# A change to a kernel

A Trainium2 kernel in raw Bass. Each change is traced through the code before it is run; then its result is given, and at the end why.

## The inputs

From the reference program:

~~~python
D_MODEL = 1024
BATCH = 1
SEQ = 256
DEPTH = 2
GRID_W = 64
N_Q_HEADS = 8
N_KV_HEADS = 2
HEAD_DIM = 64
Q_BLOCK = 128
ROPE_THETA = 10000.0
ATTN_WIDTH = N_Q_HEADS * HEAD_DIM
KV_WIDTH = N_KV_HEADS * HEAD_DIM
SGU_GROUPS = 8
SGU_WIDTH = 512
SGU_GROUP_DIM = SGU_WIDTH // SGU_GROUPS
SGU_CHUNK = 128
Q_END = ATTN_WIDTH
K_END = Q_END + KV_WIDTH
V_END = K_END + KV_WIDTH
Z_END = V_END + 2 * SGU_WIDTH
GA_END = Z_END + D_MODEL
IN_COLS = GA_END + D_MODEL
N_EXPERTS = 64
TOP_K = 8
N_GROUPS = 8
TOPK_GROUPS = 4
EXPERT_FF = 256
SHARED_FF = 256
ROUTED_SCALE = 2.5
MOE_BLOCK = 128
ALPHA = (2 * DEPTH) ** 0.25
BETA = (8 * DEPTH) ** -0.25
CTX_LEN = 256
N_MIXERS = 2
N_ATT = (DEPTH + 1) // 2
N_RWKV = DEPTH // 2
ATT_Q_HEADS = D_MODEL // HEAD_DIM
ATT_KV_HEADS = ATT_Q_HEADS // 4
ATT_GROUP = ATT_Q_HEADS // ATT_KV_HEADS
WINDOW = 128
BLOCK = 128
ROPE_BASE = 10000.0
RWKV_HEADS = D_MODEL // HEAD_DIM
DECAY_LORA = 64
ICLR_LORA = 64
GATE_LORA = 128
D_FF = 4 * D_MODEL
def setup_inputs(seed=0):
    out = dict(first_inputs(seed))
    for name, value in second_inputs(seed + 1).items():
        if name != "x":
            out[name + "_2"] = value
    return out
def setup_inputs(seed=0):
    import zlib
    import numpy as np
    out = dict(_drawn_inputs(seed))
    spreads = {}
    factors = {'q_scale': 8.0,
     'k_scale': 8.0,
     'sgu_ln_g': 8.0,
     'sgu_ln_b': 8.0,
     'b_spatial': 8.0,
     'w_branch_a': 2.785,
     'att_q_gain_2': 8.0,
     'att_k_gain_2': 8.0,
     'att_sink_2': 8.0,
     'rwkv_w1_2': 5.009,
     'rwkv_w2_2': 4.826,
     'rwkv_gn_g_2': 2.769,
     'rwkv_gn_b_2': 28.036}
    for name, (base, spread) in spreads.items():
        noise = np.random.default_rng([zlib.crc32(name.encode()), seed]).standard_normal(out[name].shape)
        drawn = base * np.exp(spread * noise) if base else spread * noise
        out[name] = jnp.asarray(drawn.astype(out[name].dtype))
    for name, factor in factors.items():
        out[name] = (out[name] * factor).astype(out[name].dtype)
    return out
~~~

## The kernel

This version passes the check below. Parts that the changes do not touch are left out, as marked.

~~~python
import math
from contextlib import ExitStack
import numpy as np
import concourse.bass as bass
from concourse import mybir
from concourse.alu_op_type import AluOpType as ALU
ACT = mybir.ActivationFunctionType
F32 = mybir.dt.float32
F32R = mybir.dt.float32r
AX = mybir.AxisListType.X
ALPHA = 4.0 ** 0.25
NRING = 5
# ... lines 13 to 18 left out
class Values:
# ... lines 20 to 23 left out
    def last(self, *keys):
# ... lines 25 to 27 left out
        self.sem, self.at, self.n = sem, at, 0
    def __call__(self, key=None, by=1):
# ... lines 30 to 37 left out
class Banks:
    def __init__(self, tiles):
        self.tiles, self.of = tiles, {}
        self.restart()
    def restart(self):
        self.freed, self.turn, self.among = [() for _ in self.tiles], 0, range(8)
    def take(self, key, *freed):
        i = self.among[self.turn % len(self.among)]
        self.turn += 1
        return self.hold(i, key, *freed)
    def hold(self, i, key, *freed):
        old, self.freed[i], self.of[key] = self.freed[i], freed, self.tiles[i]
        return self.tiles[i], old
class Slots:
    def __init__(self, tiles, places, landed):
        self.places, self.tiles, self.landed, self.of, self.at = places, tiles, landed, {}, {}
# ... lines 54 to 56 left out
    def take(self, key, used):
        i = self.turn % self.size
        self.turn = i + 1
        old, self.used[i], self.of[key], self.at[key] = self.used[i], used, self.tiles[i], self.places[i]
        return i, self.tiles[i], old
# ... lines 62 to 73 left out
    def act(self, out, in_, func, key=None, bias=0.0, scale=1.0, accum=None):
        more = {} if accum is None else {"accum_out": accum}
        self.e.wait_ge(*self.done.now())
        self.e.activation(out, in_, func, bias=bias, scale=scale, **more).then_inc(*self.done(key))
    def cp(self, out, in_, key=None):
        self.act(out, in_, ACT.Copy, key)
    def fma(self, out, in_, scale, bias, key=None):
        self.act(out, in_, ACT.Identity, key, bias=bias, scale=scale)
# ... lines 82 to 84 left out
    def tt(self, out, a, b, op, key=None):
        self.e.wait_ge(*self.done.now())
        self.e.tensor_tensor(out, a, b, op).then_inc(*self.done(key))
    def stt(self, out, a, s, b, op0, op1, key=None):
        self.e.wait_ge(*self.done.now())
        self.e.scalar_tensor_tensor(out, a, s, b, op0, op1).then_inc(*self.done(key))
    def ts(self, out, a, s1, s2, op0, op1, key=None):
        more = (s1, None, op0) if op1 is None else (s1, s2, op0, op1)
        self.e.wait_ge(*self.done.now())
        self.e.tensor_scalar(out, a, *more).then_inc(*self.done(key))
    def fma(self, out, in_, scale, bias, key=None):
        self.ts(out, in_, scale, bias, ALU.mult, ALU.add, key)
    def red(self, out, a, op, key=None):
        self.e.wait_ge(*self.done.now())
        self.e.tensor_reduce(out, a, AX, op).then_inc(*self.done(key))
    def rcp(self, out, a, key=None):
        self.e.wait_ge(*self.done.now())
        self.e.reciprocal(out, a).then_inc(*self.done(key))
    def cp(self, out, a, key=None):
        self.e.wait_ge(*self.done.now())
        self.e.tensor_copy(out, a).then_inc(*self.done(key))
    def ms(self, out, value, key=None):
        self.e.wait_ge(*self.done.now())
        self.e.memset(out, value).then_inc(*self.done(key))
    def top8(self, out, a, key=None):
        self.e.wait_ge(*self.done.now())
        self.e.max(out, a).then_inc(*self.done(key))
    def drop8(self, out, vals, a, imm, key=None):
        self.e.wait_ge(*self.done.now())
        self.e.match_replace(out, vals, a, imm).then_inc(*self.done(key))
    def bns(self, out, a, key=None):
        self.e.wait_ge(*self.done.now())
        self.e.bn_stats(out, a).then_inc(*self.done(key))
    def bna(self, out, a, key=None):
        self.e.wait_ge(*self.done.now())
        self.e.bn_aggr(out, a).then_inc(*self.done(key))
    def scan(self, out, a, b, key=None):
# ... lines 122 to 129 left out
def group(pe, out, pairs, start=True, stop=True):
    ins = None
    for i, (a, b) in enumerate(pairs):
        ins = pe.matmul(out, a, b, start=start and i == 0, stop=stop and i == len(pairs) - 1)
    return ins
def program(nc, D, out):
    ctx = ExitStack()
    with ctx:
        def sb(name, n):
            return ctx.enter_context(nc.sbuf_tensor(name, [128, n], F32))
        at = Values()
# ... lines 141 to 144 left out
        with nc.sbuf_tensor("rounded", [128, NROUND], F32R) as rounded:
            pass
        arena = sb("arena", ARENA + NRING * 2048)
        XS = sb("XS", 2048)
        ident = sb("ident", 128)
# ... lines 150 to 164 left out
        psum = Banks([ctx.enter_context(nc.psum_tensor(f"ps{i}", [128, 512], F32)) for i in range(8)])
# ... lines 166 to 168 left out
        made = signal("pe_made")
# ... lines 170 to 177 left out
        tiles = [arena[:, o:o + 2048] for o in place]
# ... lines 179 to 197 left out
        def load(sp, key, used, src, parts=None, also=()):
            i, tile, old = weights.take(key, [used, *also])
# ... lines 200 to 204 left out
            dst = tile[:, 0:src.shape[1]] if parts is None else tile.rearrange("p (a b) -> p a b", a=parts)
            sp.dma_start(dst, src).then_inc(*weights.landed[i](key, 16))
        def freed(pe, old):
            for key in old:
                pe.wait_ge(*at[key])
# ... lines 210 to 224 left out
        def mods(blk, l, *vs):
            return at.last(*[("mod", blk, l, v, 3) for v in vs])
# ... lines 227 to 230 left out
        def pe_pump(pe):
            def opens(n, blk, l, v, q):
                w = weights.of["ada", n].rearrange("p (k c) -> p k c", k=8)
                b, old = psum.take(("ada rows", n), ("ada stage", n))
# ... lines 235 to 241 left out
            def closes(n, blk, l, v, q):
                st = stage[:, n % 2 * 256:n % 2 * 256 + 256]
                b, old = psum.take(("ada turned", n), ("ada out", n))
# ... lines 245 to 248 left out
                else:
                    pe.wait_ge(*at["ident"])
                    for c in range(2):
                        ins = pe.transpose(b[:, c * 128:c * 128 + 128], st[:, c * 128:c * 128 + 128], ident[:, :])
                ins.then_inc(*made(("ada turned", n)))
            return Pump(opens, closes)
        def dve_pump(dve):
            do = VectorSteps(dve, formed)
            def opens(n, blk, l, v, q):
                if n > 1:
                    dve.wait_ge(*at["ada turned", n - 2])
                dve.wait_ge(*at["ada rows", n])
                do.cp(stage[:, n % 2 * 256:n % 2 * 256 + 256], psum.of["ada rows", n][:, 0:256], ("ada stage", n))
            def closes(n, blk, l, v, q):
                b = psum.of["ada turned", n]
                dve.wait_ge(*at["ada turned", n])
# ... lines 265 to 290 left out
        def turned_pe(pe, l, which):
            xk = XS[:, :].rearrange("p (t d k) -> p t k d", t=2, k=8)
            for k2 in range(4):
                b, old = psum.take(("turned", l, which, k2), ("turned out", l, which, 2 * k2 + 1))
                freed(pe, old)
                for kk in range(2):
                    for t in range(2):
                        c = kk * 256 + t * 128
                        ins = pe.transpose(b[:, c:c + 128], xk[:, t, 2 * k2 + kk, :], ident[:, :])
                ins.then_inc(*made(("turned", l, which, k2)))
        def turned_out(eng, do, mine, dst, l, which):
            o = l * 32 + which * 16
            for k in range(8):
                if k // 2 % 2 != mine:
                    continue
                if k % 2 == 0:
                    eng.wait_ge(*at["turned", l, which, k // 2])
                do.fma(dst[:, k * 256:k * 256 + 256], psum.of["turned", l, which, k // 2][:, k % 2 * 256:k % 2 * 256 + 256],
                       mod1[:, o + 8 + k:o + 9 + k], mod1[:, o + k:o + k + 1], ("turned out", l, which, k))
        def turned_done(eng, l, which):
            eng.wait_ge(*at["turned out", l, which, 5])
            eng.wait_ge(*at["turned out", l, which, 7])
# ... lines 313 to 332 left out
        def rope_dve(dve, do, key, src, tmp, nt, nh, gain, cs, sn, swap):
            ss = small[:, 64:64 + nt * nh].rearrange("p (t h) -> p t h", t=nt)
            do.tt(tmp, src, src, ALU.mult)
# ... lines 336 to 338 left out
            do.tt(src, src, bc(ss, 3, 64), ALU.mult)
            do.tt(src, src, bc(gain, 1, nt), ALU.mult)
            for t in range(2):
                s_, t_ = src[:, t], tmp[:, t]
# ... lines 343 to 397 left out
        def attend_pe(pe, pump, H):
            name = H.name
            psum.among = range(6)
            for what, h, g in H.order():
                if what == "scores":
                    nk = 256 * H.spans[h]
                    for t in range(2):
                        b, old = psum.take((name, "s", h, t), (name, "p", h, t))
# ... lines 406 to 408 left out
                        if masked:
                            o = 128 - 128 * t
                            ins = pe.matmul(b[:, o:o + 128], ident[:, :], H.mask[:, t, o:o + 128], start=False, stop=True)
# ... lines 412 to 415 left out
                elif what == "turn":
                    b, old = psum.take((name, "turned", h, g), (name, "turned out", h, g))
                    freed(pe, old)
                    pe.wait_ge(*at[name, "p", h, 1])
                    for c in range(2):
                        for t in range(2):
                            o, kc = c * 256 + t * 128, (2 * g + c) * 128
                            ins = pe.transpose(b[:, o:o + 128], H.weights_of(h, t)[:, kc:kc + 128], ident[:, :])
                    ins.then_inc(*made((name, "turned", h, g)))
                elif what == "values":
# ... lines 426 to 430 left out
                    pe.wait_ge(*at[name, "turned out", h, g])
# ... lines 432 to 438 left out
                elif what == "back":
                    for i in range(2):
                        b, old = psum.take((name, "back", h, i), (name, "back out", h, i))
# ... lines 442 to 444 left out
                        for a in range(2):
                            for t in range(2):
                                o = (2 * i + a) * 128
                                ins = pe.transpose(b[:, a * 256 + t * 128:a * 256 + t * 128 + 128],
                                                   H.O[:, h, t, o:o + 128], ident[:, :])
                        ins.then_inc(*made((name, "back", h, i)))
            psum.among = range(8)
        def attend_out(eng, do, mine, H, what, h, g):
            name = H.name
            if what == "turn":
                ti, before = H.buffer(h, g)
                if ti == mine:
                    if before:
                        eng.wait_ge(*at[name, "values", *before])
                    eng.wait_ge(*at[name, "turned", h, g])
                    do.cp(H.PT[:, ti * 512:ti * 512 + 512], psum.of[name, "turned", h, g][:, 0:512],
                          (name, "turned out", h, g))
# ... lines 462 to 465 left out
        def attend_dve(dve, pump, H):
            do, name = VectorSteps(dve, formed), H.name
            for what, h, g in H.order():
                two = slice(2 * h, 2 * h + 2)
                all_ = slice(16 * h, 16 * h + 16)
# ... lines 471 to 499 left out
        def attend_act(act, H):
            do, name = ScalarSteps(act, acted), H.name
            for what, h, g in H.order():
                if what == "scores":
                    act.wait_ge(*at[name, "max", h])
                    if h > 3:
                        act.wait_ge(*at[name, "turned", h - 4, H.spans[h - 4] - 1])
# ... lines 507 to 510 left out
                elif what == "sinks":
                    all_ = slice(16 * h, 16 * h + 16)
# ... lines 513 to 515 left out
        def ended(eng, name, *others):
            for other in others:
                eng.wait_ge(*at["end", name, other])
# ... lines 519 to 521 left out
        class MixerMemory:
            def __init__(self):
                (self.hT, self.PQ, self.PQt, self.Z, self.GS, self.qT, self.kT, self.oaT, self.obT, self.yT,
# ... lines 525 to 529 left out
                self.Zv = self.Z.rearrange("p (t n) -> p t n", t=2)
# ... lines 531 to 541 left out
        M = MixerMemory()
# ... lines 543 to 548 left out
        def mixer_pool(pool, l):
# ... lines 550 to 554 left out
            for dst, src in ((M.gain, D["qk_gain"][l].partition_broadcast(128)), (M.tabs, D["rope1"]),
# ... lines 556 to 559 left out
                pool.dma_start(dst, src).then_inc(*tables["mixer"](("mixer", l), 16) if dst is M.ws else tables["mixer"](None, 16))
# ... lines 561 to 579 left out
        def mixer_pe(pe, pump, l):
            pump.until(0, l, 0, 1)
            pe.wait_ge(*at["ident"])
# ... lines 583 to 585 left out
            for i in range(7):
                w = weights.of["w_in", l, i].rearrange("p (k c) -> p k c", k=8)
                pe.wait_ge(*at["w_in", l, i])
                for t in range(2):
                    b, old = psum.take(("pz", l, i, t), ("pz out", l, i, t))
# ... lines 591 to 593 left out
            for i in range(7, 15):
                w = weights.of["w_in", l, i].rearrange("p (k c) -> p k c", k=8)
                pe.wait_ge(*at["w_in", l, i])
                for c in range(2):
                    b, old = psum.take(("gates", l, i, c), ("gates out", l, i, c))
# ... lines 599 to 604 left out
            for a in range(3):
                b, old = psum.take(("qkT", l, a), ("qkT out", l, a))
                freed(pe, old)
                for s in range(2):
                    for t in range(2):
                        if a < 2:
                            src = M.q4[:, t, 4 * a + 2 * s:4 * a + 2 * s + 2, :].rearrange("p h d -> p (h d)")
                        else:
                            src = M.TM[:, t * 256 + s * 128:t * 256 + s * 128 + 128]
                        ins = pe.transpose(b[:, s * 256 + t * 128:s * 256 + t * 128 + 128], src, ident[:, :])
# ... lines 615 to 620 left out
            for gg in range(2):
                b, old = psum.take(("sgu", l, gg), ("sgu out", l, gg))
# ... lines 623 to 629 left out
            for a in range(2):
                b, old = psum.take(("obT", l, a), ("obT out", l, a))
                freed(pe, old)
                for s in range(2):
                    for t in range(2):
                        ins = pe.transpose(b[:, s * 256 + t * 128:s * 256 + t * 128 + 128],
                                           M.Zv[:, t, (2 * a + s) * 128:(2 * a + s) * 128 + 128], ident[:, :])
# ... lines 637 to 641 left out
            for hf in range(2):
# ... lines 643 to 646 left out
                for c in range(4):
                    mt = hf * 4 + c
                    b, old = psum.take(("y", l, mt), ("y out", l, mt))
# ... lines 650 to 655 left out
            for i in range(4):
                w = weights.of["w_out", l, i].rearrange("p (k c) -> p k c", k=8)
                pe.wait_ge(*at["w_out", l, i])
                for t in range(2):
                    b, old = psum.take(("mixed", l, i, t), ("mixed out", l, i, t))
# ... lines 661 to 691 left out
        def mixer_dve(dve, pump, l):
# ... lines 693 to 701 left out
            def pairs(v):
                if len(v.shape) == 3:
                    w_ = v.rearrange("p h (j e) -> p h j e", e=2)
                    return w_[:, :, :, 0], w_[:, :, :, 1]
                w_ = v.rearrange("p (j e) -> p j e", e=2)
                return w_[:, :, 0], w_[:, :, 1]
            dve.wait_ge(*at["mixer", l])
            rope_dve(dve, do, ("mixer", l), M.q4, M.t4, 2, 10, M.g3, M.tb[:, 0], M.tb[:, 1], pairs)
# ... lines 710 to 757 left out
            do.stt(M.Z, XS[:, :], ALPHA, M.Z, ALU.mult, ALU.add)
            ln_dve(dve, do, ("mixer", l), M.Z, M.lg, M.lb, XS[:, :])
# ... lines 760 to 829 left out
        def moe_pe(pe, pump, l):
# ... lines 831 to 863 left out
            def down(wd, first, last):
                wv = wd.rearrange("p (j d) -> p j d", j=2)
                for t in range(2):
                    for nh in range(2):
                        for j in range(2):
                            ins = pe.matmul(psum.tiles[ACC + t * 2 + nh][:, :],
                                            E.HX[:, 512 + j * 256 + t * 128:512 + j * 256 + t * 128 + 128],
                                            wv[:, j, nh * 512:nh * 512 + 512], start=first and j == 0, stop=last and j == 1)
# ... lines 872 to 885 left out
            for p, new, Q, ks, n in rounds(l):
# ... lines 887 to 892 left out
                if p >= 0:
                    pe.wait_ge(*at["hp", l, p])
                    for j in range(2):
                        ins = pe.transpose(b[:, j * 128:j * 128 + 128], E.HP[:, j * 128:j * 128 + 128], ident[:, :])
# ... lines 897 to 899 left out
                if new is not None:
                    pe.wait_ge(*at["chosen", l, new // 2])
                    for t in range(2):
                        c = t * 256 + new % 2 * 128
                        ins = pe.transpose(b[:, 256 + t * 128:384 + t * 128], E.SelW[new // 2 % 2][:, c:c + 128], ident[:, :])
                ins.then_inc(*made(("turned back", l, p)))
# ... lines 906 to 948 left out
                def block():
                    for e in (2 * new, 2 * new + 1):
# ... lines 951 to 954 left out
                        b, old = psum.hold(3, ("over turned", l, e), ("over hw", l, e))
# ... lines 956 to 959 left out
                        with pe.If(full):
# ... lines 961 to 964 left out
                            for t in range(2):
                                pe.wait_ge(*at["over h", l, e, t])
                                for j in range(2):
                                    ins = pe.transpose(b[:, j * 256 + t * 128:j * 256 + t * 128 + 128],
                                                       E.HA[:, 512 + t * 256 + j * 128:640 + t * 256 + j * 128], ident[:, :])
                            ins.then_inc(*over_pe(("over turned", l, e)))
# ... lines 971 to 1033 left out
        def moe_dve(dve, pump, l):
# ... lines 1035 to 1048 left out
            for t in range(2):
# ... lines 1050 to 1053 left out
                e64 = slice(t * 64, t * 64 + 64)
# ... lines 1055 to 1111 left out
            for p, new, Q, ks, n in rounds(l):
                if p >= 0:
                    dve.wait_ge(*at["turned back", l, p])
                    do.cp(E.HTT, psum.tiles[p % 2][:, 0:256], ("htt", l, p))
                if new is not None:
                    b1 = psum.tiles[p % 2]
                    dve.wait_ge(*at["turned back", l, p])
                    do.red(E.ws[new % 2], b1[:, 256:512], ALU.add)
                    do.ts(E.ST[new % 2], b1[:, 256:512], 0.0, None, ALU.not_equal, None, ("st out", l, new))
                if p >= 0:
                    for nh in range(2):
                        y = slice(nh * 512, nh * 512 + 512)
# ... lines 1124 to 1133 left out
                def block():
                    more = VectorSteps(dve, over_dve)
                    for e in (2 * new, 2 * new + 1):
# ... lines 1137 to 1140 left out
                        dve.wait_ge(*at["over turned", l, e])
                        more.cp(E.HX[:, 512:1024], psum.of["over turned", l, e][:, :], ("over hw", l, e))
# ... lines 1143 to 1157 left out
        def norm_pe(pe, key, s, sq, *waits):
            b, old = psum.take((key, "squares", s), (key, "root", s))
# ... lines 1160 to 1206 left out
        def mlp_pe(pe, pump, l, nseg):
# ... lines 1208 to 1213 left out
            for i in range(16):
                w = weights.of["mlp1", l, i].rearrange("p (k c) -> p k c", k=8)
                pe.wait_ge(*at["mlp1", l, i])
                for c in range(2):
                    b, old = psum.take(("h1", l, 2 * i + c), ("relu", l, 2 * i + c))
# ... lines 1219 to 1221 left out
            for mt in range(8):
                b, old = psum.take(("mlp", l, mt), ("mlp added", l, mt))
# ... lines 1224 to 1275 left out
        B = AttentionMemory()
# ... lines 1277 to 1301 left out
        def turning_pe(pe, s, src):
            sv = src.rearrange("p (t n) -> p t n", t=2)
            for k2 in range(4):
                b, old = psum.take(("columns", s, k2), ("columns out", s, k2))
                freed(pe, old)
                for kk in range(2):
                    for t in range(2):
                        k = 2 * k2 + kk
                        ins = pe.transpose(b[:, kk * 256 + t * 128:kk * 256 + t * 128 + 128], sv[:, t, k * 128:k * 128 + 128],
                                           ident[:, :])
                ins.then_inc(*made(("columns", s, k2)))
        def attention_pe(pe, pump):
# ... lines 1314 to 1323 left out
            for i in range(6):
                w = weights.of["wqkv", i].rearrange("p (k c) -> p k c", k=8)
                pe.wait_ge(*at["wqkv", i])
                for t in range(4):
                    b, old = psum.take(("qkv", i, t), ("qkv out", i, t))
# ... lines 1329 to 1332 left out
            for a in range(12):
                b, old = psum.take(("qkT 2", a), ("qkT 2 out", a))
                freed(pe, old)
                for t in range(4):
                    if a < 8:
                        src = B.q4[:, t, 2 * a:2 * a + 2, :].rearrange("p h d -> p (h d)")
                    else:
                        src = B.TM[:, t * 512 + (a - 8) * 128:t * 512 + (a - 8) * 128 + 128]
                    ins = pe.transpose(b[:, t * 128:t * 128 + 128], src, ident[:, :])
# ... lines 1342 to 1348 left out
            for i in range(4):
                w = weights.of["w_o", i].rearrange("p (k c) -> p k c", k=8)
                pe.wait_ge(*at["w_o", i])
                for c in range(2):
                    b, old = psum.take(("attended", 2 * i + c), ("attended out", 2 * i + c))
# ... lines 1354 to 1420 left out
        class ScanMemory:
            def __init__(self):
                r, k_, kk, b_, sg0, sg1, vT, z0, z1, self.cs, self.bo, self.kvec = carve(
                    0, *[2048] * 7, 512, 512, 1088, 128, 8)
                self.base = 7 * 2048 + 1024 + 1088 + 128 + 8
                self.r, self.k, self.kk, self.b, self.vT = (v8(a) for a in (r, k_, kk, b_, vT))
                self.sg = v8(sg0), v8(sg1)
                self.Z = [z.rearrange("p (a v) -> p a v", a=8) for z in (z0, z1)]
# ... lines 1429 to 1432 left out
                self.Y = self.sg
# ... lines 1434 to 1439 left out
        R = ScanMemory()
        class ScanBuffers:
            def __init__(self, d):
                (AR, BK, GB, GK, GL0, GL1, Xn, Xt, Y, BN, KN, VN, C, Ep, pc) = carve(
                    R.base + d * 9240, *[1024] * 4, *[512] * 9, 520, 16)
                self.AR, self.BK, self.GB, self.GK = (
                    a.rearrange("p (a e t) -> p a e t", a=8, e=2) for a in (AR, BK, GB, GK))
                self.GL = [v8(GL0), v8(GL1)]
                self.Xn, self.Xt, self.Y, self.BN, self.KN, self.VN, self.C = (v8(a) for a in (Xn, Xt, Y, BN, KN, VN, C))
                self.T, self.U = self.GL[0], self.Y
# ... lines 1450 to 1456 left out
        SB = [ScanBuffers(d) for d in range(2)]
# ... lines 1458 to 1477 left out
        def features_pe(pe, pump, s):
# ... lines 1479 to 1482 left out
            def wide(m, src, qs):
                for q in qs:
                    w = weights.of["w_rkv", s, m, q].rearrange("p (k c) -> p k c", k=8)
                    b, old = psum.take(("wide", s, m, q), ("wide out", s, m, q))
                    freed(pe, old)
                    pe.wait_ge(*at["w_rkv", s, m, q])
                    for c in range(2):
                        for k in range(8):
                            if c == 0 and q == 0:
                                pe.wait_ge(*at["mix", s, m, k])
                            ins = pe.matmul(b[:, c * 256:c * 256 + 256], w[:, k, c * 128:c * 128 + 128], src[:, k, :],
                                            start=k == 0, stop=k == 7)
                    ins.then_inc(*made(("wide", s, m, q)))
            def lora(name, src, m, n, low, nd):
                w = weights.of[name + "1", s][:, 0:8 * n].rearrange("p (k c) -> p k c", k=8)
                b, old = psum.take(("low " + name, s), ("low " + name + " out", s))
# ... lines 1499 to 1501 left out
                group(pe, b[0:n, 0:256], [(w[:, k, :], src[:, k, :]) for k in range(8)]).then_inc(*made(("low " + name, s)))
# ... lines 1503 to 1505 left out
                for d in range(nd):
                    for q in range(4):
                        b, old = psum.take(("up " + name, s, d, q), ("up " + name + " out", s, d, 2 * q + 1))
# ... lines 1509 to 1526 left out
        def sums_pe(pe, key, src, ready):
            pe.wait_ge(*at["scan"])
            pe.wait_ge(*at[ready])
            for q in range(4):
                b, old = psum.take((key, q), (key, "out", q))
                freed(pe, old)
                for c in range(2):
                    ins = pe.matmul(b[:, c * 256:c * 256 + 256], R.bo, src[:, 2 * q + c, :], start=True, stop=True)
                ins.then_inc(*made((key, q)))
        def features_act(act, s, before):
# ... lines 1537 to 1559 left out
            wide(2, R.vT, range(2))
            for q in range(4):
                act.wait_ge(*at[("kk", s), q])
                do.act(R.xx[:, 2 * q:2 * q + 2, :], halves_of((("kk", s), q)), ACT.Sqrt, (("kk", s), "out", q))
            wide(2, R.vT, range(2, 4))
            lora("a", 64, ACT.Copy, R.low[1], lambda d: vec("a0"), [R.aT])
            end(("features", s), "act", acted)
        def features_dve(dve, pump, s, before):
            do, key = VectorSteps(dve, formed), ("scan", s)
            ended(dve, before, "pe", "act")
            if s == 1:
                do.ts(R.kvec, vec("k_a"), -1.0, 1.0, ALU.mult, ALU.add)
                for d in range(2):
                    do.ms(R.Z[d], 0.0, ("z", "start", d))
                do.ms(scanm, 1.0)
                do.ms(scanm.rearrange("p (c t) -> p c t", t=64)[:, :, 0:1], 0.0)
                pump.until(1, 1, 0, 1, 2)
            hp, xx = R.hp, R.xx
            do.ms(hp[:, :, 0:1], 0.0)
            do.ms(hp[:, :, 257:258], 0.0)
            norm_dve(dve, do, key, 1, 0, s, R.mixa, R.R, R.AB, R.dst_of)
            dve.wait_ge(*at[key, "normed", s, 7])
            do.tt(xx, hp[:, :, 0:256], hp[:, :, 2:258], ALU.add)
            do.stt(xx, xx, 0.5, hp[:, :, 1:257], ALU.mult, ALU.subtract)
            bufs = [R.mixa, R.mixb]
            def mix(m, dst):
                mu = vec(f"mu{m}")
                m = {0: 0, 1: 3, 2: 1, 3: 2, 4: 4, 5: 5}[m]
                for k in range(8):
                    do.stt(dst[:, k, :], xx[:, k, :], mu[:, k:k + 1], hp[:, k, 1:257], ALU.mult, ALU.add, ("mix", s, m, k))
            n = 0
            if s == 0:
                mix(0, bufs[0])
                n = 1
            mix(1, bufs[n % 2])
            if s == 0:
                dve.wait_ge(*at["wide", s, 0, 3])
            mix(2, bufs[(n + 1) % 2])
            dve.wait_ge(*at["low w", s])
            mix(3, bufs[(n + 2) % 2])
            dve.wait_ge(*at["wide", s, 1, 3])
            mix(4, bufs[(n + 3) % 2])
            if s == 0:
                mix(5, R.xg)
            for d in range(2):
                dve.wait_ge(*at["up w out", s, d, 7])
                sg = R.sg[d].rearrange("p k t -> p (k t)")
                for q in range(4):
                    f = slice(q * 512, q * 512 + 512)
                    do.scan(sg[:, f], scanm, sg[:, f])
            dve.wait_ge(*at["wide out", s, 1, 3])
            for k in range(8):
                do.ts(R.kk[:, k, :], R.k[:, k, :], vec("k_k")[:, k:k + 1], None, ALU.mult, None)
            do.tt(xx, R.kk, R.kk, ALU.mult, ("kk squared", s))
            dve.wait_ge(*at[("kk", s), "out", 3])
            do.ts(xx, xx, 1e-12, None, ALU.max, None)
            do.rcp(xx, xx)
            do.tt(R.kk, R.kk, xx, ALU.mult)
            dve.wait_ge(*at["up a out", s, 0, 7])
            do.tt(R.b, R.kk, R.aT, ALU.mult)
            for k in range(8):
                do.ts(R.aT[:, k, :], R.aT[:, k, :], vec("k_a")[:, k:k + 1], R.kvec[:, k:k + 1], ALU.mult, ALU.add)
            do.tt(R.k, R.k, R.aT, ALU.mult)
            end(("features", s), "dve", formed)
        def chunks(d):
            return range(4) if d == 0 else range(3, -1, -1)
        def in_turn(*ways):
            ways = list(ways)
            while ways:
                for w in list(ways):
                    if next(w, "over") == "over":
                        ways.remove(w)
        def steps(s, d):
            order = list(chunks(d))
            for j, c in enumerate(order):
                if j:
                    z = "z", s, d, order[j - 1]
                else:
                    z = ("z", "start", d) if s == 1 else ("z", 1, d, order[-1])
                yield j, c, z, order[j + 1] if j < 3 else None
        def each_head():
# ... lines 1641 to 1646 stand in the diff
            def bank(key, *freed_by):
# ... lines 1648 to 1727 stand in the diff
            def bank(key):
                return v8(psum.of[key][:, :])
            def out(dst, key):
                act.wait_ge(*at[key])
                do.cp(dst, bank(key), (key[0] + " out", *key[1:]))
            def decays(j, c):
                sums = R.sg[d][:, :, c * 64:c * 64 + 64]
                if j:
                    act.wait_ge(*at["k", s, d, chunks(d)[j - 1]])
                do.act(m.pc[j % 2], sums[:, :, 63], ACT.Exp, ("pc", s, d, c), scale=-EXPM05)
                if d == 0:
                    if j:
                        act.wait_ge(*at["ar", s, d, chunks(d)[j - 1]])
                    do.act(m.C, sums, ACT.Exp, ("inverse", s, d, c), scale=EXPM05)
                    do.act(m.Ep[:, :, 1:65], sums, ACT.Exp, ("decays", s, d, c), scale=-EXPM05)
                else:
                    act.wait_ge(*at["from the end", s, d, c])
                    do.act(m.C, m.Ep[:, :, 0:64], ACT.Exp, ("inverse", s, d, c), scale=EXPM05)
                    do.act(m.Ep, m.Ep, ACT.Exp, ("decays", s, d, c), scale=-EXPM05)
            for j, c, _, after in steps(s, d):
                def key(*what):
                    return what[0], s, d, c, *what[1:]
                if j == 0:
                    decays(0, c)
# ... lines 1752 to 1760 stand in the diff
                    if lev == 2 and after is not None:
                        decays(j + 1, after)
                    yield
                    yield
                out(m.T, key("t"))
                yield
                out(m.U, key("u"))
                yield
                if s == 0:
                    out(R.Y[d][:, :, c * 64:c * 64 + 64], key("y"))
                yield
        def scan_dve(dve, s, d):
            do, m, ne = VectorSteps(dve, formed), SB[d], 2 if s == 0 else 1
            def bank(key):
                return v8(psum.of[key][:, :])
            def from_the_end(c):
                sums = R.sg[d][:, :, c * 64:c * 64 + 64]
                do.tt(m.Ep[:, :, 1:65], bc(sums[:, :, 63], 2, 64), sums, ALU.subtract)
                do.cp(m.Ep[:, :, 0], sums[:, :, 63], ("from the end", s, d, c))
            def scaled(j, c):
                t = slice(c * 64, c * 64 + 64)
                if j:
                    dve.wait_ge(*at["y" if s == 0 else "dz", s, d, chunks(d)[j - 1]])
                dve.wait_ge(*at["decays", s, d, c])
                do.stt(m.AR[:, :, 0, :], R.kk[:, :, t], -1.0, m.after, ALU.mult, ALU.mult, ("ar", s, d, c) if s else None)
                if s == 0:
                    do.tt(m.AR[:, :, 1, :], R.r[:, :, t], m.until, ALU.mult, ("ar", s, d, c))
            dve.wait_ge(*at["scan"])
            if d == 0:
                do.ms(m.Ep[:, :, 0:1], 1.0)
            for j, c, z, after in steps(s, d):
                def key(*what):
                    return what[0], s, d, c, *what[1:]
                if j == 0:
                    if d == 1:
                        from_the_end(c)
                    scaled(0, c)
                for name, dst in (("gb", m.GB), ("gk", m.GK)):
                    for q in range(ne):
                        dve.wait_ge(*at[key(name, q)])
                        n = 8 // ne
                        do.tt(dst[:, n * q:n * q + n, 0:ne, :],
                              psum.of[key(name, q)][:, :].rearrange("p (a e t) -> p a e t", a=n, e=ne),
                              bc(m.mG[:, 0:ne, :], 1, n), ALU.mult, key(name + " out", q))
                yield
                yield
                yield
                for lev in range(1, 6):
                    if lev == 1 and d == 1 and after is not None:
                        from_the_end(after)
                    yield
                    if lev < 5:
                        dve.wait_ge(*at[key("xn", lev)])
                        dve.wait_ge(*at[key("xn out", 0)])
                        do.tt(m.Xn, m.Xn, bank(key("xn", lev)), ALU.add, key("xn out", lev))
                    dve.wait_ge(*at[key("xt", lev)])
                    do.tt(m.Xt, m.Xt, bank(key("xt", lev)), ALU.add, key("xt out", lev))
                    yield
                yield
                yield
                dve.wait_ge(*at[key("dz")])
                do.tt(R.Z[d], R.Z[d], bank(key("dz")), ALU.add, key("dz out"))
                dve.wait_ge(*at[key("pc")])
                do.tt(R.Z[d], R.Z[d], bc(m.pc[j % 2], 2, 64), ALU.mult, key("z"))
                if after is not None:
                    scaled(j + 1, after)
                yield
        def scan_pool(pool, s, d):
            do, m = VectorSteps(pool, filled), SB[d]
            def grown(j, c):
                t = slice(c * 64, c * 64 + 64)
                if j:
                    pool.wait_ge(*at["kn", s, d, chunks(d)[j - 1]])
                pool.wait_ge(*at["inverse", s, d, c])
                do.tt(m.BK[:, :, 0, :], R.b[:, :, t], m.C, ALU.mult, ("b", s, d, c))
                do.tt(m.BK[:, :, 1, :], R.k[:, :, t], m.C, ALU.mult, ("k", s, d, c))
            for j, c, z, after in steps(s, d):
                def key(*what):
                    return what[0], s, d, c, *what[1:]
                if j == 0:
                    grown(0, c)
                pool.wait_ge(*at[key("gb out", 1 if s == 0 else 0)])
                do.tt(m.GL[0], m.GB[:, :, 0, :], bc(m.level[0], 1, 8), ALU.mult)
                do.tt(m.Xt, m.GL[0], bc(m.I, 1, 8), ALU.add, key("xt out", 0))
                do.tt(m.GL[1], m.GB[:, :, 0, :], bc(m.level[1], 1, 8), ALU.mult, key("level", 1))
# ... lines 1846 to 1848 left out
                for lev in range(1, 6):
                    if lev < 5:
                        if lev > 1:
                            pool.wait_ge(*at[key("ax", lev - 1)])
                        do.tt(m.GL[(lev + 1) % 2], m.GB[:, :, 0, :], bc(m.level[lev + 1], 1, 8), ALU.mult,
                              key("level", lev + 1))
                    if lev == 3 and after is not None:
# ... lines 1856 to 1870 left out
        def rwkv_pe(pe, pump):
# ... lines 1872 to 1876 left out
            for d in range(2):
                w = weights.of["g1", d][:, 0:1024].rearrange("p (k c) -> p k c", k=8)
                b, old = psum.take(("gate low", d), ("gate low out", d))
# ... lines 1880 to 1882 left out
                sums_pe(pe, ("mean", d), R.Y[d], ("end", ("scan", 0), "act"))
# ... lines 1884 to 1887 left out
                for q in range(4):
                    b, old = psum.take(("gate up", d, q), ("gate up out", d, q))
# ... lines 1890 to 1896 left out
            for i in range(4):
                w = weights.of["rw_o", i].rearrange("p (k c) -> p k c", k=8)
                pe.wait_ge(*at["rw_o", i])
                for c in range(2):
                    b, old = psum.take(("read out", 2 * i + c), ("read out added", 2 * i + c))
# ... lines 1902 to 1905 left out
        def rwkv_act(act):
# ... lines 1907 to 1913 left out
            for d in range(2):
# ... lines 1915 to 1919 left out
                do.act(R.tq, R.Y[d], ACT.Square, ("centred", d))
# ... lines 1921 to 1925 left out
        def rwkv_dve(dve, pump):
# ... lines 1927 to 1939 left out
            for q in range(4):
                dve.wait_ge(*at["bonus", q])
                do.tt(bonus[:, 2 * q:2 * q + 2, :], R.vT[:, 2 * q:2 * q + 2, :], halves_of(("bonus", q)), ALU.mult,
                      ("bonus", "out", q))
            for d in range(2):
                Yd = R.Y[d]
# ... lines 1946 to 1961 left out
            do.tt(R.Oh, R.Y[0], R.Y[1], ALU.add, "both")
# ... lines 1963 to 1967 left out
        def last_pe(pe):
            pe.wait_ge(*at["end", ("mlp", 1), "dve"])
            for k2 in range(4):
                b, old = psum.take(("rows", k2), ("rows out", k2))
                freed(pe, old)
                for t in range(2):
                    for kk in range(2):
                        k = 2 * k2 + kk
                        ins = pe.transpose(b[:, t * 256 + kk * 128:t * 256 + kk * 128 + 128], X[0][:, k, t * 128:t * 128 + 128],
                                           ident[:, :])
# ... lines 1978 to 2050 left out
        def pool(gp):
            gp.memset(ident[:, :], 0.0).then_inc(*filled("zeros"))
            gp.wait_ge(*at["zeros"])
            gp.affine_select(out=ident[:, :], in_=ident[:, :], compare_op=ALU.not_equal, fill=1.0, base=0,
                             pattern=[[-1, 128]], channel_multiplier=1).then_inc(*filled("ident"))
# ... lines 2056 to 2071 left out
        for engine in (sync, tensor, scalar, vector, pool):
            engine(rehearsal)
        at.counting = False
# ... lines 2075 to 2092 left out
def vs(v):
    return np.ascontiguousarray(np.asarray(v).reshape(-1, 128).T)
def both(a, f):
    return np.stack([f(a[l]) for l in range(a.shape[0])])
def layout(I):
    I = {k: np.asarray(v) for k, v in I.items()}
# ... lines 2099 to 2108 left out
    for l in range(2):
        b = I["b_ada"][l].reshape(6, 1024)
        put(f"b_ada{l}", np.concatenate([vi(b[i]) for i in (0, 1, 3, 4)], 1))
        put(f"b_sp{l}", np.ascontiguousarray(I["b_spatial"][l].T))
# ... lines 2113 to 2157 left out
    row, col = (t // 64 - 2).astype(np.float32), (t % 64 - 32).astype(np.float32)
# ... lines 2159 to 2166 left out
def layout2(I):
# ... lines 2168 to 2199 left out
        same = i[:, None] // (2 * m_) == i[None, :] // (2 * m_)
        return (same & (i[:, None] % (2 * m_) < m_) & (i[None, :] % (2 * m_) >= m_)).astype(np.float32)
    parts = []
    for d in range(2):
        f = (lambda x: x) if d == 0 else (lambda x: x.T)
        parts += [np.tile(f(x), (2, 1)) for x in [up, inc] + [half(2 ** lev) for lev in range(6)]]
# ... lines 2206 to 2226 left out
~~~

## The check

Each version is built for the chip and then run in the instruction-level simulator with its race detector on. The run must end, and the outputs must be finite and agree with the reference within bounds. A version can fail by a data race, a semaphore race, a deadlock, NaN or inf, wrong values, a read of memory that it has not written, or a refusal by the build. The simulator fills memory that was never written with NaN and refuses most reads of bytes that still belong to an earlier tile.

## Change 1, to the kernel above

~~~diff
--- before.py
+++ after.py
@@ -1641,6 +1641,8 @@
             for a in range(8):
                 for o in (0, 64):
                     yield a, slice(o, o + 64)
+        def other(o):
+            return slice(64, 128) if o.start == 0 else slice(0, 64)
         def scan_pe(pe, s, d):
             m, ne = SB[d], 2 if s == 0 else 1
             Z = R.Z[d]
@@ -1648,80 +1650,111 @@
                 b, old = psum.take(key, *freed_by)
                 freed(pe, old)
                 return v8(b[:, :])
-            def heads(b, lhs, rhs, start=True, stop=True):
+            def heads(b, lhs, rhs, start=True, stop=True, cross=False):
                 for a, o in each_head():
-                    ins = pe.matmul(b[o, a, :], lhs[o, a, :], rhs[o, a, :], start=start and a == 0, stop=stop and a == 7)
-                return ins
-            def turned(b, src):
+                    yield pe.matmul(b[other(o) if cross else o, a, :], lhs[o, a, :], rhs[o, a, :], start=start and a == 0,
+                                    stop=stop and a == 7)
+            def turned(b, src, cross=False):
                 for a, o in each_head():
-                    ins = pe.matmul(b[o, a, :], src[o, a, :], ident[o, o], start=True, stop=True)
-                return ins
+                    yield pe.matmul(b[other(o) if cross else o, a, :], src[o, a, :], ident[o, o], start=True, stop=True)
+            def pairs(b, q, e, cross):
+                for a in range(8 // ne * q, 8 // ne * (q + 1)):
+                    for o in (slice(0, 64), slice(64, 128)):
+                        f = (a - 8 // ne * q) * 64 * ne
+                        yield pe.matmul(b[other(o) if cross else o, f:f + 64 * ne], m.BK[o, a, e, :],
+                                        m.AR[o, a, 0:ne, :].rearrange("p e t -> p (e t)"), start=True, stop=True)
+            def alternate(*ways):
+                for ends in zip(*ways):
+                    pass
+                return ends
             for j, c, z, _ in steps(s, d):
                 def key(*what):
                     return what[0], s, d, c, *what[1:]
                 pe.wait_ge(*at[key("ar")])
-                for e, name in ((0, "gb"), (1, "gk")):
-                    pe.wait_ge(*at[key("b" if e == 0 else "k")])
-                    for q in range(ne):
-                        b, old = psum.take(key(name, q), key(name + " out", q))
-                        freed(pe, old)
-                        for a in range(8 // ne * q, 8 // ne * (q + 1)):
-                            for o in (slice(0, 64), slice(64, 128)):
-                                f = (a - 8 // ne * q) * 64 * ne
-                                ins = pe.matmul(b[o, f:f + 64 * ne], m.BK[o, a, e, :],
-                                                m.AR[o, a, 0:ne, :].rearrange("p e t -> p (e t)"), start=True, stop=True)
-                        ins.then_inc(*made(key(name, q)))
-                yield
-                b = bank(key("bn"), key("bn out"))
-                turned(b, m.BK[:, :, 0, :]).then_inc(*made(key("bn")))
-                b = bank(key("kn"), key("kn out"))
-                turned(b, m.BK[:, :, 1, :]).then_inc(*made(key("kn")))
-                b = bank(key("vn"), key("vn out"))
-                turned(b, R.vT[:, :, c * 64:c * 64 + 64]).then_inc(*made(key("vn")))
-                yield
-                b = bank(key("xn", 0), key("xn out", 0))
+                pe.wait_ge(*at[key("b")])
+                pe.wait_ge(*at[key("k")])
+                for q in range(ne):
+                    gb, old = psum.take(key("gb", q), key("gb out", q))
+                    freed(pe, old)
+                    gk, old = psum.take(key("gk", q), key("gk out", q))
+                    freed(pe, old)
+                    gb, gk = alternate(pairs(gb, q, 0, False), pairs(gk, q, 1, True))
+                    gb.then_inc(*made(key("gb", q)))
+                    gk.then_inc(*made(key("gk", q)))
+                yield
+                bn = bank(key("bn"), key("bn out"))
+                kn = bank(key("kn"), key("kn out"))
+                bn, kn = alternate(turned(bn, m.BK[:, :, 0, :]), turned(kn, m.BK[:, :, 1, :], True))
+                bn.then_inc(*made(key("bn")))
+                kn.then_inc(*made(key("kn")))
+                yield
+                xn = bank(key("xn", 0), key("xn out", 0))
+                vn = bank(key("vn"), key("vn out"))
                 pe.wait_ge(*at[key("xt out", 0)])
-                turned(b, m.Xt).then_inc(*made(key("xn", 0)))
+                xn, vn = alternate(turned(xn, m.Xt), turned(vn, R.vT[:, :, c * 64:c * 64 + 64], True))
+                xn.then_inc(*made(key("xn", 0)))
+                vn.then_inc(*made(key("vn")))
                 yield
                 for lev in range(1, 6):
                     b = bank(key("ax", lev), key("ax out", lev))
                     pe.wait_ge(*at[key("level", lev)])
                     pe.wait_ge(*at[key("xn out", lev - 1)])
-                    heads(b, m.GL[lev % 2], m.Xn).then_inc(*made(key("ax", lev)))
+                    ax, = alternate(heads(b, m.GL[lev % 2], m.Xn))
+                    ax.then_inc(*made(key("ax", lev)))
                     yield
+                    pe.wait_ge(*at[key("ax out", lev)])
+                    pe.wait_ge(*at[key("xt out", lev - 1)])
                     if lev < 5:
                         b = bank(key("xn", lev), key("xn out", lev))
-                        pe.wait_ge(*at[key("ax out", lev)])
-                        pe.wait_ge(*at[key("xt out", lev - 1)])
-                        heads(b, m.Xt, m.Y).then_inc(*made(key("xn", lev)))
+                        xn, = alternate(heads(b, m.Xt, m.Y))
+                        xn.then_inc(*made(key("xn", lev)))
                     b = bank(key("xt", lev), key("xt out", lev))
-                    if lev == 5:
-                        pe.wait_ge(*at[key("ax out", lev)])
-                        pe.wait_ge(*at[key("xt out", lev - 1)])
-                    heads(b, m.Y, m.Xt).then_inc(*made(key("xt", lev)))
+                    if lev < 5:
+                        xt, = alternate(heads(b, m.Y, m.Xt))
+                    else:
+                        t = bank(key("t"), key("t out"))
+                        pe.wait_ge(*at[key("vn out")])
+                        pe.wait_ge(*at[key("gk out", ne - 1)])
+                        xt, crossed = alternate(heads(b, m.Y, m.Xt),
+                                                heads(t, m.GK[:, :, 0, :], m.VN, stop=False, cross=True))
+                        crossed.then_inc(*made(key("t crossed")))
+                    xt.then_inc(*made(key("xt", lev)))
                     yield
-                b = bank(key("t"), key("t out"))
-                pe.wait_ge(*at[key("vn out")])
-                pe.wait_ge(*at[key("gk out", ne - 1)])
-                heads(b, m.GK[:, :, 0, :], m.VN, stop=False)
                 pe.wait_ge(*at[z])
-                heads(b, m.AR[:, :, 0, :], Z, start=False).then_inc(*made(key("t")))
+                pe.wait_ge(*at[key("t crossed")])
+                if s == 0:
+                    y = bank(key("y"), key("y out"))
+                    t, crossed = alternate(heads(t, m.AR[:, :, 0, :], Z, start=False),
+                                           heads(y, m.VN, m.GK[:, :, 1, :], stop=False, cross=True))
+                    crossed.then_inc(*made(key("y crossed")))
+                else:
+                    dz = bank(key("dz"), key("dz out"))
+                    t, crossed = alternate(heads(t, m.AR[:, :, 0, :], Z, start=False),
+                                           heads(dz, m.KN, m.VN, stop=False, cross=True))
+                    crossed.then_inc(*made(key("dz crossed")))
+                t.then_inc(*made(key("t")))
                 yield
                 b = bank(key("u"), key("u out"))
                 pe.wait_ge(*at[key("t out")])
                 pe.wait_ge(*at[key("xt out", 5)])
-                heads(b, m.Xt, m.T).then_inc(*made(key("u")))
-                dz = bank(key("dz"), key("dz out"))
-                heads(dz, m.KN, m.VN, stop=False)
                 if s == 0:
-                    y = bank(key("y"), key("y out"))
-                    heads(y, Z, m.AR[:, :, 1, :], stop=False)
-                    heads(y, m.VN, m.GK[:, :, 1, :], start=False, stop=False)
+                    dz = bank(key("dz"), key("dz out"))
+                    u, crossed = alternate(heads(b, m.Xt, m.T), heads(dz, m.KN, m.VN, stop=False, cross=True))
+                    crossed.then_inc(*made(key("dz crossed")))
+                else:
+                    u, = alternate(heads(b, m.Xt, m.T))
+                u.then_inc(*made(key("u")))
+                if s == 0:
+                    pe.wait_ge(*at[key("y crossed")])
+                    alternate(heads(y, Z, m.AR[:, :, 1, :], start=False, stop=False))
                 yield
                 pe.wait_ge(*at[key("u out")])
-                heads(dz, m.BN, m.U, start=False).then_inc(*made(key("dz")))
+                pe.wait_ge(*at[key("dz crossed")])
+                last, = alternate(heads(dz, m.BN, m.U, start=False))
+                last.then_inc(*made(key("dz")))
                 if s == 0:
-                    heads(y, m.U, m.GB[:, :, 1, :], start=False).then_inc(*made(key("y")))
+                    last, = alternate(heads(y, m.U, m.GB[:, :, 1, :], start=False))
+                    last.then_inc(*made(key("y")))
                 yield
         def scan_act(act, s, d):
             do, m = ScalarSteps(act, acted), SB[d]
@@ -1752,9 +1785,9 @@
                 yield
                 out(m.BN, key("bn"))
                 out(m.KN, key("kn"))
+                yield
+                out(m.Xn, key("xn", 0))
                 out(m.VN, key("vn"))
-                yield
-                out(m.Xn, key("xn", 0))
                 yield
                 for lev in range(1, 6):
                     out(m.Y, key("ax", lev))
~~~

### Trace

1. The diff, hunk by hunk.
 - `other(o)` is new and returns the opposite 64-partition half.
 - `heads`, `turned` and the new `pairs` become generators with a `cross` flag that moves the output to the other half. `alternate` zips them.
 - gb and gk are issued in pairs, gk crossed. bn pairs with kn crossed, and xn 0 with vn crossed.
 - Level 5 pairs xt with the first half of t, crossed. New keys are `t crossed`, `y crossed` and `dz crossed`.
 - The t step pairs with y's first pass (s=0) or dz's first pass (s=1). For s=0, dz's first pass pairs with u.
 - `scan_act` copies Xn before VN, one yield later than VN was copied before.

2. Does `alternate` issue every matmul? `heads` and `turned` give 8·2 = 16 each. `pairs` gives 4·2 = 8 per q when ne=2 and 16 when ne=1. The zipped ways are always equal in length, so nothing is dropped, and `ends` holds the last pair.

3. Do the values land on the right head? gk for the head at 0:64 lands at 64:128, and KN and VN swap the same way. In t's first pass, `GK[0:64]` and `VN[0:64]` both hold the head of 64:128, and the crossed output returns it to 64:128. `heads(y, m.VN, m.GK[:, :, 1, :], cross=True)` and `heads(dz, m.KN, m.VN, cross=True)` do likewise. The mask is built with `np.tile(f(x), (2, 1))`, equal in both halves, so `gk out` masks correctly. Z, AR, U, BN, GB, Xt and T remain uncrossed. The algebra is unchanged.

4. Are the operands legal? Both inputs start at o, the output at the other half. This is row tile 0 or 64 with column tile 64 or 0. The Trainium skill's TensorE page takes the row from the operands' start and the column from the output's, and lets row and column tiling compose. `ident[o, o]` shares the partitions of `src[o]`.

5. PSUM bits. In t's crossed pass, a=0 starts once on partitions 64:128 and once on 0:64. For a=1..7 the bits are clear and the data is overwritten. The second pass has `start=False` and adds. y now begins with the crossed VN/GK pass, then adds Z·AR, then U·GB. dz starts once, then adds BN·U. Interleaved groups sit in different banks, so no start clears another group's bits.

6. Bank rotation at s=0. One direction takes 4+2+2+14+4 = 26 banks a chunk, both take 52, which is 4 mod 8. First chunk: gb/gk take 0-3 and 4-7; bn, kn 0,1 and 2,3; xn, vn 4,5 and 6,7. At level 5, d=0 has xt 2, t 3 and d=1 has xt 4, t 5. Then y is 6 and 7; u, dz are 0,1 and 2,3. Bank 3 needs `t out` of d=0, whose matmuls were issued a round earlier. The next chunk starts at 4; its gk 1 of d=0 takes bank 7, freed by d=1's `y out`, and d=1's last step precedes it. No wait needs later PE work.

7. At s=1 one direction takes 2+2+2+14+3 = 23, both 46. Level 5 gives xt, t 6,7 and 0,1; dz 2 and 3; u 4 and 5. The next gb, gk take 6 and 7, which t and xt have left. Later chunks are rotations of the same order. A deadlock is not visible.

8. Does ScalarE's new order match? PE increments xn before vn, and `out(m.Xn)` precedes `out(m.VN)`. Level 1 waits for `xn out` 0; VN is first read at level 5 after `vn out`. KN has no wait of its own, but `kn out` comes earlier in the same counter than `vn out`. For GK, `gk out` at ne-1 covers both q.

9. Overwrites across chunks. The pool engine rewrites BK after the previous `kn`, which is counted after `bn`. AR is rewritten after `y` (s=0) or `dz` (s=1), both later than its last read. VN's crossed readers all precede the next chunk's vn increment. U shares Y, and u's count follows xt 5. These orders hold.

10. Increment numbering. `alternate` issues its first way first, so xt's last matmul precedes the crossed one. Yet `crossed.then_inc` is called before `xt.then_inc`. If the counter stands at n-1, `t crossed` is recorded as n and `xt` as n+1, assuming the left-out body of `__call__` counts in call order. The increment physically arriving first is xt's. So can the wait for `t crossed` pass before the last crossed matmul completes? Yes, by one matmul.

11. What that leaves exposed: crossed a=7, o=64, row tile 64, writes 0:64 of t's bank; the next pass's a=0, o=0, row tile 0, writes the same quadrants. The PSUM page warns that different row tiles must not write one bank together. `z` is an older event and does not cover it. The `in_turn` helper suggests the other direction's level-5 or t matmuls, 32 of them, lie between. The page on TensorE says matmuls start and complete in program order, so the last crossed one completes before those 32 do, and the two writes do not overlap in time. Formally only queue order holds it.

12. The other three inversions: `y crossed` is followed by the `t out` wait, whose t count includes both increments. `dz crossed` at s=1 is covered the same way, and at s=0 by `u out`. External waiters on xt, t and u wait for the higher number, so they read only finished data. The increments come from one engine in fixed order, so values are deterministic.

13. Weighing: values, bits, banks and reuse hold. The riskiest new access is `heads(t, m.AR[:, :, 0, :], Z, start=False)`, whose wait is one increment short. It is held by matmuls completing in program order with the other direction's work between. A detector that demands semaphore order between row tiles would report a bank conflict there first. The forecast leans to a pass, with that conflict as the main risk.

Verdict before the run: it passes the check (chance of passing: 62 in 100).

### Result

The version failed with a data race.

~~~text
PsumBankConflict: PSUM bank conflict (core 0): PE WRITE(ps1) and the earlier PE WRITE(ps1) both use PSUM bank 1, partitions 0-31, and nothing orders them: the earlier instruction is PE instruction #8830 and engine PE is only synchronized with PE instructions through #8829. PSUM collision: two Tensor Engine matmuls from different row tiles (stationary operands at SBUF partitions 64 and 0, tiling mode 64x64) write the same PSUM bank quadrant (partitions 0-63 and 0-63) without ordering. The PE array runs different row tiles of one tiling mode concurrently; on trn2 this is NRT error 1004 (PSUM_COLLISION) at 4 or more fp32 columns per matmul and silently wrong sums at 1-2 columns.
Prior Instruction I-20872 :  PE Matmult out=[dt.float32@ps1_set+448:[[512, 64], [1, 64]]] in=[dt.float32@arena_set+2929288:[[45384, 64], [1, 64]], dt.float32@arena_set+2925128:[[45384, 64], [1, 64]]] start_tensor_calc=False stop_tensor_calc=False tile_size=(64, 64) tile_position=(64, 0)  update:S[pe_made]++1
Current Instruction I-20914 :  PE Matmult wait:S[dve_did]>=1723 out=[dt.float32@ps1_set:[[512, 64], [1, 64]]] in=[dt.float32@arena_set+14336:[[45384, 64], [1, 64]], dt.float32@arena_set+16584:[[45384, 64], [1, 64]]] start_tensor_calc=False stop_tensor_calc=False tile_size=(64, 64) tile_position=(0, 0) 
~~~

## Trying a fix

Step 10 found the inversion and step 11 the exposed pair. Instruction #8830 on `ps1`, offset 448, is crossed a=7; synchronization stops at #8829, `xt`. Queue order does not save different row tiles. Numbering must follow issue order at all four inversions.

~~~diff
--- before.py
+++ after.py
@@ -1718,6 +1718,7 @@
                         xt, crossed = alternate(heads(b, m.Y, m.Xt),
                                                 heads(t, m.GK[:, :, 0, :], m.VN, stop=False, cross=True))
+                    xt.then_inc(*made(key("xt", lev)))
+                    if lev == 5:
                         crossed.then_inc(*made(key("t crossed")))
-                    xt.then_inc(*made(key("xt", lev)))
                     yield
                 pe.wait_ge(*at[z])
@@ -1727,4 +1728,5 @@
                     t, crossed = alternate(heads(t, m.AR[:, :, 0, :], Z, start=False),
                                            heads(y, m.VN, m.GK[:, :, 1, :], stop=False, cross=True))
+                    t.then_inc(*made(key("t")))
                     crossed.then_inc(*made(key("y crossed")))
                 else:
@@ -1732,6 +1734,6 @@
                     t, crossed = alternate(heads(t, m.AR[:, :, 0, :], Z, start=False),
                                            heads(dz, m.KN, m.VN, stop=False, cross=True))
+                    t.then_inc(*made(key("t")))
                     crossed.then_inc(*made(key("dz crossed")))
-                t.then_inc(*made(key("t")))
                 yield
                 b = bank(key("u"), key("u out"))
@@ -1741,8 +1743,9 @@
                     dz = bank(key("dz"), key("dz out"))
                     u, crossed = alternate(heads(b, m.Xt, m.T), heads(dz, m.KN, m.VN, stop=False, cross=True))
+                    u.then_inc(*made(key("u")))
                     crossed.then_inc(*made(key("dz crossed")))
                 else:
                     u, = alternate(heads(b, m.Xt, m.T))
-                u.then_inc(*made(key("u")))
+                    u.then_inc(*made(key("u")))
                 if s == 0:
                     pe.wait_ge(*at[key("y crossed")])
~~~

Each crossed key now gets the later number, matching the later final matmul, so its existing wait covers the whole first pass before the same bank is written again. Readers of `xt`, `t` and `u` get the earlier number, which is their own last matmul. No count, bank or wait is added. Buffers read by crossed matmuls are rewritten only after later events. A fault further on, hidden by this early stop, remains the main risk. Chance of passing: 88 in 100.

The patched version passed the check.

The run confirms that the reordered increments remove the conflict and that no second fault shows; the patched version was not run on a chip. The patch cures the fault and gives up only the start of t's second pass before the last crossed matmul has ended. The first try's "must follow issue order at all four inversions" is too strong: at the other three the waits for `t out` or `u out` gave the order. That the numbers follow the order of the `then_inc` calls rests on the left-out body of `__call__`; the message, which stops the synchronization at #8829, fits it.

## Why change 1 failed

The rule is that two TensorE writes from different row tiles of one tiling mode into one PSUM bank quadrant need a wait or an explicit drain that covers the earlier write; queue order is not enough. It comes from the message and the Trainium skill's PSUM page.

Before the change both passes of t were uncrossed, so one row tile wrote each quadrant and queue order sufficed.

Chip harm is unclear (not run): the message warns of error 1004, while the TensorE page has matmuls complete in program order, with the other direction's matmuls likely between.

The trace in hindsight. Step 11 went wrong. Step 10 had found the inversion, and step 11 the exact pair, `heads(t, m.AR[:, :, 0, :], Z, start=False)` after crossed a=7, o=64. It then closed the race with "matmuls start and complete in program order" and 32 intervening matmuls of the other direction. That took queue order as enough between row tiles. The PSUM page, cited in the same step, leaves their synchronization to software, and `pe.wait_ge(*at[key("t crossed")])` shows that a semaphore was meant to carry the order.

Step 13 repeated that reason with "It is held by matmuls completing in program order"; it named this conflict as the main risk yet forecast a pass. Step 12 holds for the failing version: the other three inversions were covered by `t out` or `u out`, whose waits needed the higher count. In the patched version the crossed keys carry the higher count, so their own waits give the order there. The bank counts in steps 6 and 7, 26 and 23 per direction, recount correctly from an assumed starting bank of 0.

To carry over. When interleaved matmul groups share one completion counter, compare the order in which the counter values are assigned with the order in which the incrementing matmuls are issued. Where the two differ, a wait can be short, and another wait or an explicit drain has to cover what it misses where a later access needs that order. Where passes use different row tiles of one tiling mode on one PSUM bank quadrant, require some wait or an explicit drain to cover the earlier row tile's last write there; queue order or distance does not replace it.
